# A change to a kernel

A Trainium2 kernel in Tile for eight cores. Each change is traced through the code before it is run; then its result is given, and at the end why.

## The inputs

From the reference program:

~~~python
D_MODEL = 1024
BATCH = 1
SEQ = 512
DEPTH = 1
CHUNK = 64
MIX_WIDTH = D_MODEL
ATTN_WIDTH = MIX_WIDTH // 2
ATTN_HEAD_DIM = 64
ATTN_HEADS = ATTN_WIDTH // ATTN_HEAD_DIM
ATTN_KV_HEADS = max(1, ATTN_HEADS // 4)
ATTN_GROUP = ATTN_HEADS // ATTN_KV_HEADS
WINDOW = 128
WIN_CHUNKS = WINDOW // CHUNK
DN_WIDTH = MIX_WIDTH - ATTN_WIDTH
DN_HEAD_DIM = 128
DN_HEADS = DN_WIDTH // DN_HEAD_DIM
DN_CONV_WIDTH = 4
N_EXPERTS = 32
TOP_K = 4
D_FF = D_MODEL
SWIGLU_LIMIT = 7.0
SWIGLU_ALPHA = 1.702
MOE_BLOCK = 128
NORM_EPS = 1e-6
IN_SIZES = (ATTN_HEADS * ATTN_HEAD_DIM, ATTN_KV_HEADS * ATTN_HEAD_DIM, ATTN_KV_HEADS * ATTN_HEAD_DIM,
            DN_WIDTH, DN_WIDTH, DN_WIDTH, DN_WIDTH, DN_HEADS, DN_HEADS)
IN_WIDTH = sum(IN_SIZES)
IN_SPLITS = tuple(int(s) for s in np.cumsum(IN_SIZES)[:-1])
kernel_name = "hybrid_swa_sink_gdn_moe_block"
~~~

The reference program's inputs, by name, type and shape, before any split over the cores:

~~~text
x: bfloat16 [1, 512, 1024]
norm_mix_w: bfloat16 [1, 1024]
w_in: bfloat16 [1, 1024, 2824]
attn_q_norm_w: bfloat16 [1, 64]
attn_k_norm_w: bfloat16 [1, 64]
attn_sinks: bfloat16 [1, 8]
dn_conv_w: bfloat16 [1, 4, 1536]
dn_a_log: bfloat16 [1, 4]
dn_dt_bias: bfloat16 [1, 4]
dn_out_norm_w: bfloat16 [1, 128]
w_out: bfloat16 [1, 1024, 1024]
norm_ffn_w: bfloat16 [1, 1024]
router_w: bfloat16 [1, 1024, 32]
router_b: bfloat16 [1, 32]
expert_w_gate_up: bfloat16 [1, 32, 1024, 2048]
expert_b_gate_up: bfloat16 [1, 32, 2048]
expert_w_down: bfloat16 [1, 32, 1024, 1024]
expert_b_down: bfloat16 [1, 32, 1024]
~~~

## The kernel

This version passes the check below. Parts that the changes do not touch are left out, as marked.

~~~python
from concourse import mybir, bass
BF = mybir.dt.bfloat16
F = mybir.dt.float32
I32 = mybir.dt.int32
A = mybir.AluOpType
AF = mybir.ActivationFunctionType
X = mybir.AxisListType.X
E8 = ("core_a", "core_b", "hbm")
RG = [list(range(8))]
EPS = 1e-6
C = 128
def input_shard_spec():
    return {
        "expert_w_gate_up": (None, E8, None, None),
        "expert_w_down": (None, E8, None, None),
        "expert_b_gate_up": (None, E8, None),
    }
class Arena:
    def __init__(self, pool, limit):
        self.pool, self.limit, self.held, self.names = pool, limit, [], {}
    def __call__(self, name, shape, dtype, s, e):
        if name in self.names:
            return self.pool.tile(shape, dtype, name=name, tag=name, offset=self.names[name])
        n = 1
        for d in shape[1:]:
            n *= d
        size = -(-n * mybir.dt.size(dtype) // 32) * 32
        self.place(name, size, s, e)
        return self.pool.tile(shape, dtype, name=name, tag=name, offset=self.names[name])
    def place(self, name, size, s, e):
        off = 0
        for o, z, s2, e2 in sorted(self.held):
            if s2 <= e and s <= e2 and o < off + size and off < o + z:
                off = o + z
        assert off + size <= self.limit, (name, off, size, [(q, sum(h[1] for h in self.held if h[2] <= q <= h[3])) for q in range(s, e + 1)])
        self.held.append((off, size, s, e))
        self.names[name] = off
def kernel(tc, ins, outs):
    nc = tc.nc
    V, S, G, T, P = nc.vector, nc.scalar, nc.gpsimd, nc.tensor, nc.sync
# ... lines 41 to 44 left out
    E = mybir.EngineType
    SYNC = mybir.DependencyInfo(mybir.DependencyClass.Sync, mybir.DependencyReason.DATA)
    def merge(gens, until=None):
        while gens:
            for g in list(gens):
                try:
                    next(g)
                except StopIteration:
                    gens.remove(g)
                    if g is until:
                        return
    with tc.sbuf_pool(name="sb", bufs=1) as pool, tc.psum_pool(name="pp", bufs=8) as pp:
        al = Arena(pool, 207 * 1024)
        def ps(dt=F):
            return pp.tile([128, 512] if dt == F else [128, 1024], dt, name="ps", tag="ps")
        spans = {"w00": (0, 60), "w01": (0, 60), "w10": (0, 60), "w11": (0, 52), "w20": (0, 52),
                 "w21": (30, 52), "w02": (30, 60), "w12": (30, 60), "w22": (30, 60)}
        for nm, (s0, e0) in spans.items():
            al.place(nm, 16384, s0, e0)
        for nm, kb, s0 in (
            [("acc", 8, 40), ("S1", 4, 40), ("Sg", 4, 40)]
            + [("y%d_" % e, 2, 40) for e in range(4)]
            + [("sgt%d" % e, 1, 40) for e in range(4)]
            + [("xe0", 2, 40), ("xe1", 2, 40), ("act0", 2, 50), ("act1", 2, 50), ("act2", 2, 50), ("act3", 2, 50), ("ga0", 2, 50), ("ga1", 2, 50), ("eex", 2, 50), ("up", 2, 50)]
        ):
# ... lines 70 to 72 left out
        W = al("W", [128, 8, 648], BF, 0, 10)
# ... lines 74 to 86 left out
        bdn = al("bdn", [32, 1024], BF, 0, 45)
# ... lines 88 to 93 left out
        S.dma_start(out=wmix[:], in_=ins["norm_mix_w"][0].rearrange("(p k) -> p k", k=8))
        hd = ap_ // 2
        hf = ap_ % 2
        S.dma_start(out=cw[:, 0:128], in_=cwv[:, bass.ds(hd * 128 + 512, 128)])
        S.dma_start(out=cw[:, 128:256], in_=cwv[:, bass.ds(hd * 128, 128)])
        S.dma_start(out=cw[:, 256:320], in_=cwv[:, bass.ds(hd * 128 + hf * 64 + 1024, 64)])
        S.dma_start(out=cw[:, 320:384], in_=cwv[:, bass.ds(hd * 128 + (1 - hf) * 64 + 1024, 64)])
# ... lines 101 to 106 left out
        P.dma_start(out=W[:, :, 392:520], in_=wv[:, :, bass.ds(hd * 128 + 768, 128)])
        P.dma_start(out=W[:, :, 520:584], in_=wv[:, :, bass.ds(hd * 128 + hf * 64 + 1792, 64)])
        P.dma_start(out=W[:, :, 584:648], in_=wv[:, :, bass.ds(hd * 128 + (1 - hf) * 64 + 1792, 64)])
        P.dma_start(out=W[:, :, 0:64], in_=wv[:, :, bass.ds(sp * 64, 64)])
        P.dma_start(out=W[:, :, 64:128], in_=wv[:, :, bass.ds((sp // 4) * 64 + 512, 64)])
        P.dma_start(out=W[:, :, 256:264], in_=wv[:, :, 2816:2824])
        P.dma_start(out=W[:, :, 128:192], in_=wv[:, :, bass.ds((sp // 4) * 64 + 640, 64)])
        P.dma_start(out=W[:, :, 192:256], in_=wv[:, :, bass.ds(hd * 128 + hf * 64 + 2304, 64)])
        P.dma_start(out=par[:, 0:1], in_=ins["dn_a_log"][0, bass.ds(hd, 1)].partition_broadcast(128))
        P.dma_start(out=par[:, 1:2], in_=ins["dn_dt_bias"][0, bass.ds(hd, 1)].partition_broadcast(128))
        P.dma_start(out=wqk2[:, 0:1], in_=ins["attn_q_norm_w"][0].unsqueeze(1))
        P.dma_start(out=wqk2[:, 1:2], in_=ins["attn_k_norm_w"][0].unsqueeze(1))
        P.dma_start(out=sinks[:], in_=ins["attn_sinks"][0, bass.ds(sp, 1)].partition_broadcast(128))
        P.dma_start(out=onw[:], in_=ins["dn_out_norm_w"][0, bass.ds(hf * 64, 64)].partition_broadcast(128))
        wov = ins["w_out"][0]
        P.dma_start(out=wo[0:64, :, :], in_=wov[0:512, :].rearrange("(r p) n -> p r n", p=64))
        P.dma_start(out=wo[64:128, :, :], in_=wov[512:1024, :].rearrange("(r p) n -> p r n", p=64))
        P.dma_start(out=wr[:], in_=ins["router_w"][0].rearrange("(p k) n -> p k n", k=8))
        P.dma_start(out=wffk[:], in_=ins["norm_ffn_w"][0].rearrange("(p k) -> p k", k=8))
        P.dma_start(out=wffn[:], in_=ins["norm_ffn_w"][0].partition_broadcast(64))
        P.dma_start(out=rb[:], in_=ins["router_b"][0].partition_broadcast(64))
        P.dma_start(out=xo[:], in_=x[0, bass.ds(sp * 64, 64), :])
        P.dma_start(out=bdn[:], in_=ins["expert_b_down"][0])
        P.dma_start(out=bcol[:], in_=ins["expert_b_gate_up"][0].rearrange("e (a p m) -> p (e a) m", a=2, m=8))
        wgu_d, wd_d = ins["expert_w_gate_up"], ins["expert_w_down"]
        wt = {}
        late = ((0, 2), (3, 0), (3, 1), (1, 2), (2, 2), (3, 2))
        def load_w(e, j, after=None):
            wt[e, j] = w = al(("w00", "w01", "w10")[j] if e == 3 else "w%d%d" % (e, j), [128, 8, 1024], BF, 0, 0)
            src = (
                wgu_d[0, e].rearrange("(p k) n -> p k n", k=8)[:, :, j * 1024 : (j + 1) * 1024]
                if j < 2
                else wd_d[0, e].rearrange("(p k) n -> p k n", k=8)
            )
            n = 8 if (e, j) in late else 4
            for q in range(0, 8, n):
                d = P.dma_start(out=w[:, q : q + n, :], in_=src[:, q : q + n, :])
                if after is not None:
                    tc.add_manual_dep(d.ins, after.ins.name, SYNC)
# ... lines 146 to 149 left out
        identb = al("identb", [128, 128], BF, 0, 60)
        onesf = al("onesf", [128, 128], F, 0, 60)
        onesb = al("onesb", [128, 128], BF, 0, 60)
# ... lines 153 to 165 left out
        iota1 = al("iota1", [128, C], BF, 0, 60)
# ... lines 167 to 170 left out
        G.affine_select(out=identb[:], in_=onesb[:], pattern=[[-1, 128]], compare_op=A.is_equal, fill=0.0, base=0, channel_multiplier=1)
        V.memset(onesf[:], 1.0)
        G.affine_select(out=identf[:], in_=onesf[:], pattern=[[-1, 128]], compare_op=A.is_equal, fill=0.0, base=0, channel_multiplier=1)
        G.affine_select(out=sel4[:], in_=onesb[0:4, :].unsqueeze(1).to_broadcast([4, 4, 128]),
                        pattern=[[-1, 4], [0, 128]], compare_op=A.is_equal, fill=0.0, base=0, channel_multiplier=1)
# ... lines 176 to 178 left out
        G.affine_select(out=trile[:], in_=onesf[:], pattern=[[1, 128]], compare_op=A.is_ge, fill=0.0, base=0, channel_multiplier=-1)
        G.affine_select(out=negS[:], in_=wz[:, 0:128], pattern=[[1, 128]], compare_op=A.is_gt, fill=-1e30, base=0, channel_multiplier=-1)
        G.affine_select(out=negI[:], in_=wz[:, 0:128], pattern=[[1, 128]], compare_op=A.is_ge, fill=-1e30, base=0, channel_multiplier=-1)
# ... lines 182 to 198 left out
        def rsq(o, i, n):
            p = o.shape[0]
            S.activation(o, i, AF.Ln, scale=1.0 / n, bias=epst[0:p, :])
            S.activation(o, o, AF.Exp, scale=-0.5)
        def warm(n):
            pw_ = ps()
            for _ in range(n):
                T.matmul(pw_[:], lhsT=onesb[:], rhs=wz[:], start=True, stop=True)
        def fl(ap):
            return ap.rearrange("p t c -> p (t c)")
        def bc(col4, n):
            return col4.unsqueeze(2).to_broadcast([col4.shape[0], 4, n])
# ... lines 211 to 223 left out
        def wscale(eng, c0, c1):
            eng.tensor_tensor(Wp[:, :, c0:c1], W[:, :, c0:c1], wmix[:].unsqueeze(2).to_broadcast([128, 8, c1 - c0]), A.mult)
# ... lines 226 to 231 left out
        def evac(eng, t):
            eng(xT[:, :, 128 * t : 128 * (t + 1)], pts[t][:].rearrange("p (k f) -> p k f", k=8))
        def ssq(t):
            if t != 1:
                S.activation(junk[:], x_sb[:, t, :], AF.Square, accum_out=ss[:, t : t + 1])
            else:
                V.scalar_tensor_tensor(out=junk2[:], in0=x_sb[:, t, :], scalar=1.0, in1=x_sb[:, t, :], op0=A.mult, op1=A.mult, accum_out=ss[:, t : t + 1])
# ... lines 239 to 253 left out
        def rowbc(dst, cols, mask=None):
            for t in range(4):
                d = dst[:, 128 * t : 128 * (t + 1)]
                T.matmul(d, lhsT=cols[:, t : t + 1].to_broadcast([128, 128]), rhs=identf[:], start=True, stop=mask is None)
                if mask is not None:
                    T.matmul(d, lhsT=identb[:], rhs=mask[:], start=False, stop=True)
# ... lines 260 to 270 left out
        def proj(g):
            c0 = 264 + 128 * g
            pg = ps()
            pgs.append(pg)
            for k in range(8):
                T.matmul(pg[:], lhsT=Wp[:, k, c0 : c0 + 128], rhs=xT[:, k, :], start=(k == 0), stop=(k == 7))
        def pad_(g):
            V.tensor_tensor(pads[g][:, 3:515], pgs[g][:], Rb[:], A.mult)
        def conv(g):
            pc = ps()
            for j in range(4):
                T.matmul(pc[:], lhsT=diag[:, g, j, :], rhs=pads[g][:, j : j + 512], start=(j == 0), stop=(j == 3))
            S.activation(fT[g][:], pc[:], AF.Silu)
# ... lines 284 to 291 left out
        def attn_norm(t):
            qk = tok[:, t, 0:128]
            sqa = al("sqa%d" % (t % 2), [128, 128], F, 10, 29)
            s2 = ssa[:, 2 * t : 2 * t + 2]
            V.tensor_tensor(sqa[:], qk, qk, A.mult)
            V.tensor_reduce(s2, sqa[:].rearrange("p (a d) -> p a d", a=2), axis=X, op=A.add)
            rsq(s2, s2, 64)
            V.tensor_tensor(qkn[:, t, :].rearrange("p (a d) -> p a d", a=2), qk.rearrange("p (a d) -> p a d", a=2), s2.unsqueeze(2).to_broadcast([128, 2, 64]), A.mult)
        def attn_tr(t):
            if t % 2 == 0:
                aps.append(ps())
            pq = aps[-1]
            c = 128 * (t % 2)
            T.transpose(pq[0:64, c : c + 128], qkn[:, t, 0:64], identf[:])
            T.transpose(pq[0:64, 256 + c : 384 + c], qkn[:, t, 64:128], identf[:])
            if t % 2:
                hl = slice(128 * (t - 1), 128 * (t + 1))
                V.tensor_scalar(aq[:, hl], pq[0:64, 0:256], wqk[:], None, A.mult)
                S.copy(ak[:, hl], pq[0:64, 256:512])
        def tokp(t):
            pt = ps()
            for k in range(8):
                lh = xT[:, k, 128 * t : 128 * (t + 1)]
                T.matmul(pt[:, 0:264], lhsT=lh, rhs=Wp[:, k, 0:264], start=(k == 0), stop=(k == 7), skip_group_check=True)
                if k < 7:
                    T.matmul(pt[:, 0:128], lhsT=lh, rhs=wlo[:, k, :], start=False, stop=False, skip_group_check=True)
                if k == 6:
                    lh7 = xT[:, 7, 128 * t : 128 * (t + 1)]
                    T.matmul(pt[:, 0:128], lhsT=lh7, rhs=wlo[:, 7, :], start=False, stop=False, skip_group_check=True)
            S.activation(tok[:, t, :], pt[:, 0:264], AF.Copy, scale=rs[:, t : t + 1])
# ... lines 322 to 444 left out
        def newt(n):
            return al(n, [128, 2, 128], BF, 20, 29)
        def mm2(p, lh, rh, first=True, last=True):
            for i in range(2):
                T.matmul(p[:, 128 * i : 128 * (i + 1)], lhsT=lh[:, i, :], rhs=rh[:, i, :], start=first and (last or i == 0), stop=last, skip_group_check=True)
        def mmi(p, rh):
            T.matmul(p[:, 0:256], lhsT=identb[:], rhs=fl(rh), start=False, stop=False, skip_group_check=True)
# ... lines 452 to 455 left out
            def msk(eng, dst, i):
                eng.tensor_tensor(dst, Br[:, ts, :], mB[:, i, :].unsqueeze(1).to_broadcast([128, 2, 128]), A.mult)
# ... lines 458 to 504 left out
        def attention():
# ... lines 506 to 544 left out
            PT = al("PT", [128, 4, 128], BF, 20, 29)
# ... lines 546 to 571 left out
        live = [gd, ga_]
        merge(live, gd)
        live = [solve(0), solve(1), late_decay()] + live + [ogate()]
# ... lines 575 to 579 left out
        hn = [al("hn%d" % i, [128, 4, 512], BF, 29, 49) for i in range(2)]
# ... lines 581 to 605 left out
        def finish(t0, t1):
            tt = slice(t0, t1)
            o = orr[:, tt]
            rsq(o, o, 128)
            V.tensor_tensor(gz[:, tt, :], osb[:, tt, 0:64], gz[:, tt, :], A.mult)
            V.tensor_tensor(cat[:, tt, 64:128], gz[:, tt, :], o.unsqueeze(2).to_broadcast([128, t1 - t0, 64]), A.mult)
        def flip(t0, t1):
            for t in range(t0, t1):
                T.transpose(ptr[:, 128 * t : 128 * (t + 1)], cat[:, t, :], identb[:])
            S.copy(sndv[:, 128 * t0 : 128 * t1], ptr[:, 128 * t0 : 128 * t1])
        for t in range(4):
# ... lines 617 to 627 left out
            if t < 3:
# ... lines 629 to 633 left out
                else:
                    V.scalar_tensor_tensor(out=Sbn[:], in0=Sf[:], scalar=egl[:, t : t + 1], in1=pS[:, 0:128], op0=A.mult, op1=A.add)
                if t < 2:
                    Sfn = al("Sf%d" % t, [128, 128], F, 20, 29)
                    if t == 0:
                        S.copy(Sfn[:], pS[:, 0:128])
                    else:
                        V.scalar_tensor_tensor(out=Sfn[:], in0=Sf[:], scalar=egl[:, t : t + 1], in1=pS[:, 0:128], op0=A.mult, op1=A.add)
                    Sf = Sfn
            T.matmul(po[:, 0:128], lhsT=intra[:, t, :], rhs=vn[:], start=True, stop=True)
            if t < 3:
                warm(2)
            if t == 3:
                finish(0, 3)
            if t:
                V.tensor_tensor(osb[:, t, :], po[:, 0:128], qs[:], A.add)
            else:
                S.copy(osb[:, t, :], po[:, 0:128])
            S.activation(junkb[:, 128 * t : 128 * t + 128], osb[:, t, :], AF.Square, accum_out=orr[:, t : t + 1])
            if t < 3:
                Sb = Sbn
        warm(3)
        finish(3, 4)
        flip(0, 3)
# ... lines 658 to 660 left out
        for k in range(8):
            T.matmul(pmT[k // 4][:, 64 * (k % 4) : 64 * (k % 4) + 64], lhsT=xov[:, k, :], rhs=identb[0:64, 0:64], start=(k % 4 == 0), stop=False, skip_group_check=True)
        warm(4)
        bcf = al("bcf", [128, 4, 2, 8], F, 30, 60)
        V.tensor_copy(bcf[:, :, 0, :], bcol[:].rearrange("p (e a) m -> p e a m", a=2)[:, :, 0, :])
        V.tensor_scalar(bcf[:, :, 1, :], bcol[:].rearrange("p (e a) m -> p e a m", a=2)[:, :, 1, :], 1.0, None, A.add)
        wrf = al("wrf", [128, 8, 32], F, 20, 39)
        V.tensor_tensor(wrf[:], wr[:], wffk[:].unsqueeze(2).to_broadcast([128, 8, 32]), A.mult)
# ... lines 669 to 681 left out
        def wout(k):
            g = k // 4
            for r in range(8):
                mm = T.matmul(pmT[g][:, 64 * (k % 4) : 64 * (k % 4) + 64], lhsT=wov_[:, r, k, :], rhs=rcv[:, r, :], start=False, stop=(r == 7), skip_group_check=True)
            if k % 4 == 3:
                V.tensor_copy(hT[:, 4 * g : 4 * g + 4, :].rearrange("p k f -> p (k f)"), pmT[g][:, 0:256])
                S.activation(sqT[:, 256 * g : 256 * g + 256], pmT[g][:, 0:256], AF.Square)
            return mm
        def sums(g):
            for k in range(4 * g, 4 * g + 4):
                T.matmul(plg[0:64, 0:32], lhsT=hT[:, k, :], rhs=wrf[:, k, :], start=(k == 0), stop=(k == 7))
            for k in range(4 * g, 4 * g + 4):
                T.matmul(prs[0:64, 0:1], lhsT=sqT[:, 64 * k : 64 * k + 64], rhs=onesb[:, 0:1], start=(k == 0), stop=(k == 7))
        def tokmaj(g):
            for k in range(4):
                T.transpose(pth[g][0:64, 128 * k : 128 * k + 128], hT[:, 4 * g + k, :], identf[:])
# ... lines 698 to 706 left out
        load_w(2, 1, after=first)
        rsq(rs2[:], prs[0:64, 0:1], 1024)
        warm(7)
        pay = [al("pay%d" % i, [64, 512], BF, 30, 45) for i in range(2)]
        pgt_ = al("pgt_", [64, 32], F, 30, 45)
# ... lines 712 to 715 left out
        gg = pgt_
        S.activation(hw[:], pth[0][0:64, :], AF.Copy, scale=rs2[:])
        G.tensor_tensor(pay[0][:], hw[:], wfp[:, 0:512], A.mult)
        V.scalar_tensor_tensor(out=lg[:, 0:32], in0=plg[0:64, 0:32], scalar=rs2[:], in1=rb[:], op0=A.mult, op1=A.add)
        V.max(out=m8[:], in_=lg[:, 0:32])
        V.tensor_scalar(gt[:, 0:1], m8[:, 0:1], -1.0, None, A.mult)
        S.activation(eg[:], lg[:, 0:32], AF.Exp, bias=gt[:, 0:1])
        V.memset(m8[:, 4:8], -3e38)
        V.match_replace(out=mr[:], in_to_replace=m8[:], in_values=lg[:], imm_value=3e38)
        V.scalar_tensor_tensor(out=eg[:], in0=mr[:, 0:32], scalar=3e38, in1=eg[:], op0=A.is_equal, op1=A.mult, accum_out=gt[:, 1:2])
        V.reciprocal(gt[:, 1:2], gt[:, 1:2])
        V.tensor_scalar(pgt_[:], eg[:], gt[:, 1:2], None, A.mult)
        V.scalar_tensor_tensor(out=pay[1][:], in0=pth[1][0:64, :], scalar=rs2[:], in1=wfp[:, 512:1024], op0=A.mult, op1=A.mult)
        for dst, src, i in ((gat_[:], pgt_[:], 1), (hn[0][:], pay[0][:], 2), (hn[1][:], pay[1][:], 3)):
            inc = cc.remote_dma_broadcast_einops(
                dst, src.rearrange_multi_partition("(p t) f -> p t f", t=4), remote_sem=cc.sems[i], repeat="R p t f -> S (R p) t f"
# ... lines 732 to 735 left out
        T.transpose(pgt[0:32, 0:64], gg[:], identf[0:64, 0:64])
        gT = al("gT", [32, 64], BF, 40, 45)
        S.copy(gT[:], pgt[0:32, 0:64])
        S.preload_act_table_set("sigmoid_and_others")
        warm(3)
        Gm = gat_[:, :, bass.ds(vp * 4, 4)]
        M = al("M", [128, 4, 4], BF, 40, 60)
        V.tensor_scalar(M[:], Gm, 0.0, None, A.is_gt)
        ppos = ps()
        pp3 = ppos[:, 0:16].rearrange("p (t e) -> p t e", t=4)
        for t in range(4):
            T.matmul(pp3, lhsT=trib[:], rhs=M[:, t, :].unsqueeze(1).to_broadcast([128, 4, 4]), start=(t == 0), stop=False, skip_group_check=True)
        for t in range(3):
            T.matmul(pp3[:, t + 1 : 4, :], lhsT=identb[:], rhs=M[:, t, :].unsqueeze(1).to_broadcast([128, 3 - t, 4]), start=False, stop=(t == 2), skip_group_check=True)
        pos = al("pos", [128, 4, 4], F, 40, 60)
        V.scalar_tensor_tensor(out=pos[:], in0=pp3, scalar=1.0, in1=M[:], op0=A.add, op1=A.mult)
        Gmf = al("Gmf", [128, 4, 4], F, 40, 60)
        V.tensor_copy(Gmf[:], Gm)
        warm(2)
        S1 = al("S1", [128, 4, 4, C], BF, 40, 60)
        Sg = al("Sg", [128, 4, 4, C], BF, 40, 60)
        def slots(e):
            for t in range(4):
                G.tensor_scalar(Sg[:, e, t, :], iota1[:], pos[:, t, e : e + 1], Gmf[:, t, e : e + 1], A.is_equal, A.mult)
        slots(0)
        for e in range(4):
            for t in range(4):
                V.tensor_scalar(S1[:, e, t, :], iota1[:], pos[:, t, e : e + 1], None, A.is_equal)
        acc = al("acc", [128, 4, 1024], BF, 40, 60)
        xes = [al("xe%d" % i, [128, 8, C], BF, 40, 60) for i in range(2)]
        acts = [al("act%d" % i, [128, 8, C], BF, 50, 60) for i in range(4)]
        SgT = [al("sgt%d" % e, [C, 4, 128], BF, 40, 60) for e in range(4)]
        Y = [al("y%d_" % e, [C, 1024], BF, 50, 60) for e in range(4)]
        gas = [al("ga%d" % j, [128, 4 * C], F, 50, 60) for j in range(2)]
        ex, up = al("eex", [128, 4 * C], F, 50, 60), al("up", [128, 4 * C], F, 50, 60)
        hn_d = nc.dram_tensor("hn_d", [512, 1024], BF)
        for i in range(2):
            P.dma_start(out=hn_d[:, 512 * i : 512 * i + 512].rearrange("(q t) f -> q t f", t=4), in_=hn[i][:])
        xg = Y
        idx = al("idx", [128, 4], I32, 40, 60)
        def flip_x(e, xe):
            px = ps(BF)
            v = xg[e][:].rearrange("c (k f) -> c k f", k=8)
            for k in range(8):
                T.transpose(px[:, 128 * k : 128 * (k + 1)], v[:, k, :], identb[:])
            n = 4 * C
            V.tensor_copy(xe[:, 0:4, :].rearrange("p k c -> p (k c)"), px[:, 0:n])
            S.copy(xe[:, 4:8, :].rearrange("p k c -> p (k c)"), px[:, n : 2 * n])
        def gather(e, xe, rows=lambda k, t: hn[k // 4][:, t, 128 * (k % 4) : 128 * (k % 4) + 128]):
            for hh in range(2):
                px = ps()
                for k in range(4):
                    for t in range(4):
                        mm = T.matmul(px[:, C * k : C * (k + 1)], lhsT=rows(4 * hh + k, t), rhs=S1[:, e, t, :], start=(t == 0), stop=(t == 3))
                (S.copy if hh else V.tensor_copy)(xe[:, 4 * hh : 4 * hh + 4, :].rearrange("p k c -> p (k c)"), px[:, 0 : 4 * C])
            return mm
        def gate_up(e, w, xe, act, between=lambda: None):
            wgv = w[0][:].rearrange("p k (f m) -> p k m f", m=8)
            wuv = w[1][:].rearrange("p k (f m) -> p k m f", m=8)
            for j in range(2):
                if j:
                    between()
                pgu = []
                for wv_ in (wgv, wuv):
                    pg = ps()
                    for m in range(4):
                        for k in range(8):
                            T.matmul(pg[:, C * m : C * (m + 1)], lhsT=wv_[:, k, 4 * j + m, :], rhs=xe[:, k, :], start=(k == 0), stop=(k == 7))
                    pgu.append(pg)
                ga = gas[j]
                for m in range(4):
                    cl = slice(C * m, C * m + C)
                    V.tensor_scalar(ga[:, cl], pgu[0][:, cl], bcf[:, e, 0, 4 * j + m : 4 * j + m + 1], 7.0, A.add, A.min)
                S.activation(ex[:], ga[:], AF.Sigmoid, scale=1.702)
                for m in range(4):
                    cl = slice(C * m, C * m + C)
                    V.tensor_scalar(up[:, cl], pgu[1][:, cl], bcf[:, e, 1, 4 * j + m : 4 * j + m + 1], -6.0, A.add, A.max)
                V.tensor_tensor(ga[:], ga[:], ex[:], A.mult)
                V.scalar_tensor_tensor(out=act[:, 4 * j : 4 * j + 4, :].rearrange("p m c -> p (m c)"), in0=up[:], scalar=8.0, in1=ga[:], op0=A.min, op1=A.mult)
        def flip_sg(e, sgt):
            pst = ps(BF)
            for t in range(4):
                T.transpose(pst[0:C, 128 * t : 128 * (t + 1)], Sg[:, e, t, :], identb[:])
            S.copy(sgt[:].rearrange("p t c -> p (t c)"), pst[0:C, 0:512])
        def scatter(sgt, y):
            for hh in range(2):
                sl = slice(512 * hh, 512 * hh + 512)
                for t in range(4):
                    pz = ps()
                    T.matmul(pz[:], lhsT=sgt[:, t, :], rhs=y[:, sl], start=True, stop=True)
                    V.tensor_tensor(acc[:, t, sl], pz[:], acc[:, t, sl], A.add)
        g0 = gather(0, xes[0])
        pcn = ps()
        for t in range(4):
            T.matmul(pcn[0:1, 0:4], lhsT=onesb[:, 0:1], rhs=M[:, t, :], start=(t == 0), stop=(t == 3))
        cmax = al("cmax", [1, 1], F, 40, 60)
        more = al("more", [1, 1], I32, 40, 60)
        V.tensor_reduce(cmax[:], pcn[0:1, 0:4], axis=X, op=A.max)
        V.tensor_scalar(more[:], cmax[:], float(C), None, A.is_gt)
        pix = ps()
        for e in range(1, 4):
            for t in range(4):
                T.matmul(pix[:, 2 * e : 2 * e + 2], lhsT=S1[:, e, t, :], rhs=tk[:, t, :], start=(e == 1 and t == 0), stop=(e == 3 and t == 3), skip_group_check=True)
        pid = al("pid", [128, 8], F, 40, 60)
        V.tensor_copy(pid[:, 2:8], pix[:, 2:8])
        pi3 = pid[:].rearrange("p (e u) -> p e u", u=2)
        V.tensor_tensor(idx[:, 1:4], pi3[:, 1:4, 0], pi3[:, 1:4, 1], A.add)
        pbs = [ps(), ps()]
        for hh in range(2):
            T.matmul(pbs[hh][0:64, :], lhsT=gT[:], rhs=bdn[:, 512 * hh : 512 * hh + 512], start=True, stop=True)
        id16 = al("id16", [128, 16], F, 40, 45)
        V.tensor_reduce(id16[:], identb[:].rearrange("q (r p) -> q p r", p=16), axis=X, op=A.add)
        for t in range(4):
            V.tensor_copy(selt[:].rearrange("q t (p u) -> q t p u", u=4)[:, t, :, t], id16[:])
        for i in range(2):
            S.copy(hres[:].rearrange("p (f k) -> p k f", k=8)[:, 4 * i : 4 * i + 4, :], pth[i][0:64, :].rearrange("p (k f) -> p k f", k=4))
        for hh in range(2):
            sl = slice(512 * hh, 512 * hh + 512)
            V.tensor_tensor(hres[:, sl], pbs[hh][0:64, :], hres[:, sl], A.add)
        for e in range(1, 4):
            g1 = G.indirect_dma_start(xg[e][:], None, hn_d[:, :], bass.IndirectOffsetOnAxis(ap=idx[:, e : e + 1], axis=0))
            if e == 1:
                g0 = g1
        for e in range(1, 4):
            slots(e)
        G.memset(acc[:], 0.0)
        man.__exit__(None, None, None)
        load_w(0, 2, after=g0)
        def flips(e):
            if e < 3:
                flip_x(e + 1, xes[(e + 1) % 2])
            flip_sg(e, SgT[e])
        for e in range(3):
            gate_up(e, [wt[e, 0], wt[e, 1]], xes[e % 2], acts[e], lambda: flips(e))
            if e == 0:
                load_w(3, 0, after=g0)
                load_w(3, 1, after=g0)
                load_w(1, 2, after=g0)
                load_w(2, 2, after=g0)
            if e == 1:
                load_w(3, 2)
        man = tc.manual_schedule(engines={E.PE, E.Activation, E.DVE, E.Pool})
        man.__enter__()
        gate_up(3, [wt[3, 0], wt[3, 1]], xes[1], acts[3], lambda: flips(3))
        cols = [(0, 512), (512, 768), (768, 1024)]
        np_ = len(cols)
# ... lines 882 to 885 left out
        def dn(q, e):
            l, h = cols[q]
            py = ps()
            for m in range(8):
                T.matmul(py[0:C, 0 : h - l], lhsT=acts[e][:, m, :], rhs=wt[e, 2][:, m, l:h], start=(m == 0), stop=(m == 7))
            mid = (h - l) // 2
            S.copy(Y[e][:, l : l + mid], py[0:C, 0:mid])
            V.tensor_copy(Y[e][:, l + mid : h], py[0:C, mid : h - l])
        _, (m_,) = nc.values_load_multi_w_load_instructions(
            more[:], engines=[E.PE, E.Activation, E.DVE, E.SP, E.Pool], min_val=0, max_val=1, skip_runtime_bounds_check_because="a comparison's 0 or 1"
        )
        dn(0, 0)
        with tc.If(m_ == 1, preferred_fallthrough_block=False):
            osg = S1[0:C, 1, :, :]
            oact = S1[:, 2:4, :, :].rearrange("p a t c -> p (a t) c")
            hnx, wg, wu, wdn = (al(nm, [128, 8, 1024], BF, 0, 0) for nm in ("w00", "w11", "w20", "w21"))
            bq = al("bq", [128, 4], BF, 40, 60)
            bqf = al("bqf", [128, 4], F, 40, 60)
            guv = wgu_d[0].rearrange("e (p k) (a q n) -> e q a p k n", k=8, a=2, q=4)
            dnv = wd_d[0].rearrange("e (q p c) n -> e q p c n", q=4, c=2)
            bv = ins["expert_b_gate_up"][0].rearrange("e (a q p c) -> e q a p c", a=2, q=4, c=2)
            P.dma_start(out=hnx[:, 0:4, :], in_=hn_d[:, :].rearrange("(q t) f -> q t f", t=4))
            with tc.For_i(1, 512 // C, 1):
                V.tensor_scalar(pos[:], pos[:], -float(C), None, A.add)
                with tc.For_i(0, 4, 1) as o:
                    for t in range(4):
                        V.tensor_scalar(S1[:, 0, t, :], iota1[:], pos[:, t, bass.ds(o, 1)], None, A.is_equal)
                        V.tensor_scalar(Sg[:, 0, t, :], S1[:, 0, t, :], Gmf[:, t, bass.ds(o, 1)], None, A.mult)
                    gather(0, xes[0], lambda k, t: hnx[:, t, 128 * k : 128 * k + 128])
                    flip_sg(0, osg)
                    with tc.For_i(0, 4, 1) as q:
                        for a_, w in ((0, wg), (1, wu)):
                            P.dma_start(out=w[:, :, 0:256], in_=guv[bass.ds(o, 1), bass.ds(q, 1), a_].rearrange("e q p k n -> (e q p) k n"))
                            P.dma_start(out=bq[:, 2 * a_ : 2 * a_ + 2], in_=bv[bass.ds(o, 1), bass.ds(q, 1), a_].rearrange("e q p c -> (e q p) c"))
                        P.dma_start(out=wdn[:, 0:2, :], in_=dnv[bass.ds(o, 1), bass.ds(q, 1)].rearrange("e q p c n -> (e q p) c n"))
                        V.tensor_copy(bqf[:, 0:2], bq[:, 0:2])
                        V.tensor_scalar(bqf[:, 2:4], bq[:, 2:4], 1.0, None, A.add)
                        pg = ps()
                        for a_, w in ((0, wg), (1, wu)):
                            for c in range(2):
                                for k in range(8):
                                    T.matmul(
                                        pg[:, C * (2 * a_ + c) : C * (2 * a_ + c + 1)],
                                        lhsT=w[:, k, c:256:2],
                                        rhs=xes[0][:, k, :],
                                        start=(k == 0),
                                        stop=(k == 7),
                                    )
                        ga = gas[0]
                        for c in range(2):
                            cl, cu = slice(C * c, C * c + C), slice(C * c + 2 * C, C * c + 3 * C)
                            V.tensor_scalar(ga[:, cl], pg[:, cl], bqf[:, c : c + 1], 7.0, A.add, A.min)
                            V.tensor_scalar(up[:, cl], pg[:, cu], bqf[:, 2 + c : 3 + c], -6.0, A.add, A.max)
                        h2 = slice(0, 2 * C)
                        S.activation(ex[:, h2], ga[:, h2], AF.Sigmoid, scale=1.702)
                        V.tensor_tensor(ga[:, h2], ga[:, h2], ex[:, h2], A.mult)
                        V.scalar_tensor_tensor(out=oact[:, 0:2, :].rearrange("p m c -> p (m c)"), in0=up[:, h2], scalar=8.0, in1=ga[:, h2], op0=A.min, op1=A.mult)
                        py = [ps(), ps()]
                        for hh in range(2):
                            for c in range(2):
                                T.matmul(py[hh][0:C, :], lhsT=oact[:, c, :], rhs=wdn[:, c, 512 * hh : 512 * hh + 512], start=(c == 0), stop=(c == 1))
                            S.copy(Y[1][:, 512 * hh : 512 * hh + 512], py[hh][0:C, :])
                        scatter(osg, Y[1])
        dn(0, 1)
        def scat(q):
            l, h = cols[q]
            for t in range(4):
                pz = ps()
                for e in range(4):
                    T.matmul(pz[:, 0 : h - l], lhsT=SgT[e][:, t, :], rhs=Y[e][:, l:h], start=(e == 0), stop=(e == 3))
                V.tensor_tensor(part[q][:, t, :], pz[:, 0 : h - l], acc[:, t, l:h], A.add)
        col_ = tc.collective(replica_groups=RG, shared_outs=[u[:] for u in inb + gat], sems=2 * np_)
        cc = col_.__enter__()
        def send(q):
            inc = cc.remote_dma_broadcast_einops(inb[q][:], part[q][:], remote_sem=cc.sems[q], rearrange="R (S p) t n -> S (R p) t n")
            cc.wait_inc(cc.sems[q], inc, acquire=[inb[q][:]])
        def owner(q):
            l, h = cols[q]
            pz = ps()
            for t in range(4):
                T.matmul(pz[0:64, 0 : h - l], lhsT=selt[:, t, :], rhs=inb[q][:, t, :], start=(t == 0), stop=(t == 3))
            V.tensor_tensor(fin[q][:], pz[0:64, 0 : h - l], hres[:, l:h], A.add)
            inc = cc.remote_dma_broadcast_einops(gat[q][:], fin[q][:], remote_sem=cc.sems[np_ + q], repeat="R p f -> S p R f")
            cc.wait_inc(cc.sems[np_ + q], inc, acquire=[gat[q][:]])
            P.dma_start(out=out[0].rearrange("(r p) d -> p r d", p=64)[:, :, l:h], in_=gat[q][:])
# ... lines 971 to 988 left out
~~~

## The check

Each version is built for the chip and then run in the instruction-level simulator with its race detector on. The run must end, and the outputs must be finite and agree with the reference within bounds. A version can fail by a data race, a semaphore race, a deadlock, NaN or inf, wrong values, a read of memory that it has not written, or a refusal by the build. The simulator fills memory that was never written with NaN and refuses most reads of bytes that still belong to an earlier tile. Tile gives a tile its slot at its first write; tiles of one tag take their slots in the order in which the code first writes them, while other ready work may be reordered; a deadlock over slots is found when the kernel is built. The race detector takes semaphore waits and drains, with what follows from them, as order. Queue order serves between TensorE's matmuls and transposes, except in the row-tile case below; on another engine it does not order a compute instruction's write after an earlier compute instruction's read, whatever the distance. It also counts as data races, when nothing orders them, two engines on one PSUM bank and 32-partition quadrant, reads included; two matmuls from different row tiles of one tiling mode into one bank and quadrant; and two Pool instructions in which different Q7 cores both read or both write the same 16 partitions, the cores being counted from each operand's start partition. A wait on an engine's compute instruction covers its earlier compute instructions. Most reads of SBUF or PSUM bytes last written under another tensor's name are refused, padding included.

## Change 1, to the kernel above

~~~diff
--- before.py
+++ after.py
@@ -750,17 +750,35 @@
         pos = al("pos", [128, 4, 4], F, 40, 60)
         V.scalar_tensor_tensor(out=pos[:], in0=pp3, scalar=1.0, in1=M[:], op0=A.add, op1=A.mult)
         Gmf = al("Gmf", [128, 4, 4], F, 40, 60)
+        pcn = ps()
+        for t in range(4):
+            T.matmul(pcn[0:1, 0:4], lhsT=onesb[:, 0:1], rhs=M[:, t, :], start=(t == 0), stop=(t == 3))
+        pbs = [ps(), ps()]
+        for hh in range(2):
+            T.matmul(pbs[hh][0:64, :], lhsT=gT[:], rhs=bdn[:, 512 * hh : 512 * hh + 512], start=True, stop=True)
         V.tensor_copy(Gmf[:], Gm)
-        warm(2)
         S1 = al("S1", [128, 4, 4, C], BF, 40, 60)
         Sg = al("Sg", [128, 4, 4, C], BF, 40, 60)
         def slots(e):
             for t in range(4):
                 G.tensor_scalar(Sg[:, e, t, :], iota1[:], pos[:, t, e : e + 1], Gmf[:, t, e : e + 1], A.is_equal, A.mult)
+        def picks(e):
+            for t in range(4):
+                V.tensor_scalar(S1[:, e, t, :], iota1[:], pos[:, t, e : e + 1], None, A.is_equal)
+        picks(0)
+        cmax = al("cmax", [1, 1], F, 40, 60)
+        more = al("more", [1, 1], I32, 40, 60)
+        V.tensor_reduce(cmax[:], pcn[0:1, 0:4], axis=X, op=A.max)
+        V.tensor_scalar(more[:], cmax[:], float(C), None, A.is_gt)
         slots(0)
-        for e in range(4):
-            for t in range(4):
-                V.tensor_scalar(S1[:, e, t, :], iota1[:], pos[:, t, e : e + 1], None, A.is_equal)
+        banks = []
+        def bank(dt=F):
+            if not banks:
+                return ps(dt)
+            if dt == BF:
+                return banks[0]
+            banks.append(banks.pop(1))
+            return banks[-1]
         acc = al("acc", [128, 4, 1024], BF, 40, 60)
         xes = [al("xe%d" % i, [128, 8, C], BF, 40, 60) for i in range(2)]
         acts = [al("act%d" % i, [128, 8, C], BF, 50, 60) for i in range(4)]
@@ -774,21 +792,25 @@
         xg = Y
         idx = al("idx", [128, 4], I32, 40, 60)
         def flip_x(e, xe):
-            px = ps(BF)
+            px = bank(BF)
             v = xg[e][:].rearrange("c (k f) -> c k f", k=8)
             for k in range(8):
                 T.transpose(px[:, 128 * k : 128 * (k + 1)], v[:, k, :], identb[:])
             n = 4 * C
             V.tensor_copy(xe[:, 0:4, :].rearrange("p k c -> p (k c)"), px[:, 0:n])
             S.copy(xe[:, 4:8, :].rearrange("p k c -> p (k c)"), px[:, n : 2 * n])
-        def gather(e, xe, rows=lambda k, t: hn[k // 4][:, t, 128 * (k % 4) : 128 * (k % 4) + 128]):
+        def gather(sel, xe, between=lambda: None):
             for hh in range(2):
-                px = ps()
+                px = bank()
                 for k in range(4):
                     for t in range(4):
-                        mm = T.matmul(px[:, C * k : C * (k + 1)], lhsT=rows(4 * hh + k, t), rhs=S1[:, e, t, :], start=(t == 0), stop=(t == 3))
-                (S.copy if hh else V.tensor_copy)(xe[:, 4 * hh : 4 * hh + 4, :].rearrange("p k c -> p (k c)"), px[:, 0 : 4 * C])
-            return mm
+                        T.matmul(px[:, C * k : C * (k + 1)], lhsT=hn[hh][:, t, 128 * k : 128 * k + 128], rhs=sel[:, t, :], start=(t == 0), stop=(t == 3))
+                if hh == 0:
+                    between()
+                    V.tensor_copy(xe[:, 0:4, :].rearrange("p k c -> p (k c)"), px[:, 0 : 4 * C])
+                else:
+                    V.tensor_copy(xe[:, 4:6, :].rearrange("p k c -> p (k c)"), px[:, 0 : 2 * C])
+                    S.copy(xe[:, 6:8, :].rearrange("p k c -> p (k c)"), px[:, 2 * C : 4 * C])
         def gate_up(e, w, xe, act, between=lambda: None):
             wgv = w[0][:].rearrange("p k (f m) -> p k m f", m=8)
             wuv = w[1][:].rearrange("p k (f m) -> p k m f", m=8)
@@ -797,7 +819,7 @@
                     between()
                 pgu = []
                 for wv_ in (wgv, wuv):
-                    pg = ps()
+                    pg = bank()
                     for m in range(4):
                         for k in range(8):
                             T.matmul(pg[:, C * m : C * (m + 1)], lhsT=wv_[:, k, 4 * j + m, :], rhs=xe[:, k, :], start=(k == 0), stop=(k == 7))
@@ -812,27 +834,23 @@
                     V.tensor_scalar(up[:, cl], pgu[1][:, cl], bcf[:, e, 1, 4 * j + m : 4 * j + m + 1], -6.0, A.add, A.max)
                 V.tensor_tensor(ga[:], ga[:], ex[:], A.mult)
                 V.scalar_tensor_tensor(out=act[:, 4 * j : 4 * j + 4, :].rearrange("p m c -> p (m c)"), in0=up[:], scalar=8.0, in1=ga[:], op0=A.min, op1=A.mult)
-        def flip_sg(e, sgt):
-            pst = ps(BF)
-            for t in range(4):
-                T.transpose(pst[0:C, 128 * t : 128 * (t + 1)], Sg[:, e, t, :], identb[:])
+        def flip_sg(sg, sgt):
+            pst = bank(BF)
+            for t in range(4):
+                T.transpose(pst[0:C, 128 * t : 128 * (t + 1)], sg[:, t, :], identb[:])
             S.copy(sgt[:].rearrange("p t c -> p (t c)"), pst[0:C, 0:512])
         def scatter(sgt, y):
             for hh in range(2):
                 sl = slice(512 * hh, 512 * hh + 512)
                 for t in range(4):
-                    pz = ps()
+                    pz = bank()
                     T.matmul(pz[:], lhsT=sgt[:, t, :], rhs=y[:, sl], start=True, stop=True)
                     V.tensor_tensor(acc[:, t, sl], pz[:], acc[:, t, sl], A.add)
-        g0 = gather(0, xes[0])
-        pcn = ps()
-        for t in range(4):
-            T.matmul(pcn[0:1, 0:4], lhsT=onesb[:, 0:1], rhs=M[:, t, :], start=(t == 0), stop=(t == 3))
-        cmax = al("cmax", [1, 1], F, 40, 60)
-        more = al("more", [1, 1], I32, 40, 60)
-        V.tensor_reduce(cmax[:], pcn[0:1, 0:4], axis=X, op=A.max)
-        V.tensor_scalar(more[:], cmax[:], float(C), None, A.is_gt)
-        pix = ps()
+        def picks123():
+            for e in range(1, 4):
+                picks(e)
+        gather(S1[:, 0, :, :], xes[0], picks123)
+        pix = bank()
         for e in range(1, 4):
             for t in range(4):
                 T.matmul(pix[:, 2 * e : 2 * e + 2], lhsT=S1[:, e, t, :], rhs=tk[:, t, :], start=(e == 1 and t == 0), stop=(e == 3 and t == 3), skip_group_check=True)
@@ -840,10 +858,71 @@
         V.tensor_copy(pid[:, 2:8], pix[:, 2:8])
         pi3 = pid[:].rearrange("p (e u) -> p e u", u=2)
         V.tensor_tensor(idx[:, 1:4], pi3[:, 1:4, 0], pi3[:, 1:4, 1], A.add)
-        pbs = [ps(), ps()]
-        for hh in range(2):
-            T.matmul(pbs[hh][0:64, :], lhsT=gT[:], rhs=bdn[:, 512 * hh : 512 * hh + 512], start=True, stop=True)
-        id16 = al("id16", [128, 16], F, 40, 45)
+        for e in range(1, 4):
+            g1 = G.indirect_dma_start(xg[e][:], None, hn_d[:, :], bass.IndirectOffsetOnAxis(ap=idx[:, e : e + 1], axis=0))
+            if e == 1:
+                g0 = g1
+        for e in range(1, 4):
+            slots(e)
+        G.memset(acc[:], 0.0)
+        _, (m_,) = nc.values_load_multi_w_load_instructions(
+            more[:], engines=[E.PE, E.Activation, E.DVE, E.SP, E.Pool], min_val=0, max_val=1, skip_runtime_bounds_check_because="a comparison's 0 or 1"
+        )
+        with tc.If(m_ == 1, preferred_fallthrough_block=False):
+            osel, oslg, oact, osg, ox = acts[0][:, 0:4, :], acts[0][:, 4:8, :], acts[1], SgT[3], xes[1]
+            banks += [ps(BF), ps(), ps(), ps()]
+            wg, wu = wt[1, 1][:, :, 0:256], wt[1, 1][:, :, 256:512]
+            wdn = wt[1, 1][:, 0:4, 512:1024].rearrange("p (c h) n -> p c h n", c=2)
+            oy = al("oy", [C, 1024], BF, 40, 60)
+            bq = al("bq", [128, 4], BF, 40, 60)
+            bqf = al("bqf", [128, 4], F, 40, 60)
+            guv = wgu_d[0].rearrange("e (p k) (a q n) -> e q a p k n", k=8, a=2, q=4)
+            dnv = wd_d[0].rearrange("e (q p c) n -> e q p c n", q=4, c=2)
+            bv = ins["expert_b_gate_up"][0].rearrange("e (a q p c) -> e q a p c", a=2, q=4, c=2)
+            with tc.For_i(1, 512 // C, 1):
+                V.tensor_scalar(pos[:], pos[:], -float(C), None, A.add)
+                with tc.For_i(0, 4, 1) as o:
+                    for t in range(4):
+                        V.tensor_scalar(osel[:, t, :], iota1[:], pos[:, t, bass.ds(o, 1)], None, A.is_equal)
+                        V.tensor_scalar(oslg[:, t, :], osel[:, t, :], Gmf[:, t, bass.ds(o, 1)], None, A.mult)
+                    gather(osel, ox)
+                    flip_sg(oslg, osg)
+                    with tc.For_i(0, 4, 1) as q:
+                        for a_, w in ((0, wg), (1, wu)):
+                            P.dma_start(out=w, in_=guv[bass.ds(o, 1), bass.ds(q, 1), a_].rearrange("e q p k n -> (e q p) k n"))
+                            P.dma_start(out=bq[:, 2 * a_ : 2 * a_ + 2], in_=bv[bass.ds(o, 1), bass.ds(q, 1), a_].rearrange("e q p c -> (e q p) c"))
+                        P.dma_start(out=wdn, in_=dnv[bass.ds(o, 1), bass.ds(q, 1)].rearrange("e q p c (h n) -> (e q p) c h n", h=2))
+                        V.tensor_copy(bqf[:, 0:2], bq[:, 0:2])
+                        V.tensor_scalar(bqf[:, 2:4], bq[:, 2:4], 1.0, None, A.add)
+                        pg = bank()
+                        for a_, w in ((0, wg), (1, wu)):
+                            for c in range(2):
+                                for k in range(8):
+                                    T.matmul(
+                                        pg[:, C * (2 * a_ + c) : C * (2 * a_ + c + 1)],
+                                        lhsT=w[:, k, c:256:2],
+                                        rhs=ox[:, k, :],
+                                        start=(k == 0),
+                                        stop=(k == 7),
+                                    )
+                        ga = gas[0]
+                        for c in range(2):
+                            cl, cu = slice(C * c, C * c + C), slice(C * c + 2 * C, C * c + 3 * C)
+                            V.tensor_scalar(ga[:, cl], pg[:, cl], bqf[:, c : c + 1], 7.0, A.add, A.min)
+                            V.tensor_scalar(up[:, cl], pg[:, cu], bqf[:, 2 + c : 3 + c], -6.0, A.add, A.max)
+                        h2 = slice(0, 2 * C)
+                        S.activation(ex[:, h2], ga[:, h2], AF.Sigmoid, scale=1.702)
+                        V.tensor_tensor(ga[:, h2], ga[:, h2], ex[:, h2], A.mult)
+                        V.scalar_tensor_tensor(out=oact[:, 0:2, :].rearrange("p m c -> p (m c)"), in0=up[:, h2], scalar=8.0, in1=ga[:, h2], op0=A.min, op1=A.mult)
+                        py = [bank(), bank()]
+                        for hh in range(2):
+                            for c in range(2):
+                                T.matmul(py[hh][0:C, :], lhsT=oact[:, c, :], rhs=wdn[:, c, hh, :], start=(c == 0), stop=(c == 1))
+                            S.copy(oy[:, 512 * hh : 512 * hh + 512], py[hh][0:C, :])
+                        scatter(osg, oy)
+            banks.clear()
+            P.dma_start(out=wt[1, 1][:], in_=wgu_d[0, 1].rearrange("(p k) n -> p k n", k=8)[:, :, 1024:2048])
+        id16 = al("id16", [128, 16], F, 40, 60)
         V.tensor_reduce(id16[:], identb[:].rearrange("q (r p) -> q p r", p=16), axis=X, op=A.add)
         for t in range(4):
             V.tensor_copy(selt[:].rearrange("q t (p u) -> q t p u", u=4)[:, t, :, t], id16[:])
@@ -852,19 +931,12 @@
         for hh in range(2):
             sl = slice(512 * hh, 512 * hh + 512)
             V.tensor_tensor(hres[:, sl], pbs[hh][0:64, :], hres[:, sl], A.add)
-        for e in range(1, 4):
-            g1 = G.indirect_dma_start(xg[e][:], None, hn_d[:, :], bass.IndirectOffsetOnAxis(ap=idx[:, e : e + 1], axis=0))
-            if e == 1:
-                g0 = g1
-        for e in range(1, 4):
-            slots(e)
-        G.memset(acc[:], 0.0)
         man.__exit__(None, None, None)
         load_w(0, 2, after=g0)
         def flips(e):
             if e < 3:
                 flip_x(e + 1, xes[(e + 1) % 2])
-            flip_sg(e, SgT[e])
+            flip_sg(Sg[:, e, :, :], SgT[e])
         for e in range(3):
             gate_up(e, [wt[e, 0], wt[e, 1]], xes[e % 2], acts[e], lambda: flips(e))
             if e == 0:
@@ -891,61 +963,7 @@
             mid = (h - l) // 2
             S.copy(Y[e][:, l : l + mid], py[0:C, 0:mid])
             V.tensor_copy(Y[e][:, l + mid : h], py[0:C, mid : h - l])
-        _, (m_,) = nc.values_load_multi_w_load_instructions(
-            more[:], engines=[E.PE, E.Activation, E.DVE, E.SP, E.Pool], min_val=0, max_val=1, skip_runtime_bounds_check_because="a comparison's 0 or 1"
-        )
         dn(0, 0)
-        with tc.If(m_ == 1, preferred_fallthrough_block=False):
-            osg = S1[0:C, 1, :, :]
-            oact = S1[:, 2:4, :, :].rearrange("p a t c -> p (a t) c")
-            hnx, wg, wu, wdn = (al(nm, [128, 8, 1024], BF, 0, 0) for nm in ("w00", "w11", "w20", "w21"))
-            bq = al("bq", [128, 4], BF, 40, 60)
-            bqf = al("bqf", [128, 4], F, 40, 60)
-            guv = wgu_d[0].rearrange("e (p k) (a q n) -> e q a p k n", k=8, a=2, q=4)
-            dnv = wd_d[0].rearrange("e (q p c) n -> e q p c n", q=4, c=2)
-            bv = ins["expert_b_gate_up"][0].rearrange("e (a q p c) -> e q a p c", a=2, q=4, c=2)
-            P.dma_start(out=hnx[:, 0:4, :], in_=hn_d[:, :].rearrange("(q t) f -> q t f", t=4))
-            with tc.For_i(1, 512 // C, 1):
-                V.tensor_scalar(pos[:], pos[:], -float(C), None, A.add)
-                with tc.For_i(0, 4, 1) as o:
-                    for t in range(4):
-                        V.tensor_scalar(S1[:, 0, t, :], iota1[:], pos[:, t, bass.ds(o, 1)], None, A.is_equal)
-                        V.tensor_scalar(Sg[:, 0, t, :], S1[:, 0, t, :], Gmf[:, t, bass.ds(o, 1)], None, A.mult)
-                    gather(0, xes[0], lambda k, t: hnx[:, t, 128 * k : 128 * k + 128])
-                    flip_sg(0, osg)
-                    with tc.For_i(0, 4, 1) as q:
-                        for a_, w in ((0, wg), (1, wu)):
-                            P.dma_start(out=w[:, :, 0:256], in_=guv[bass.ds(o, 1), bass.ds(q, 1), a_].rearrange("e q p k n -> (e q p) k n"))
-                            P.dma_start(out=bq[:, 2 * a_ : 2 * a_ + 2], in_=bv[bass.ds(o, 1), bass.ds(q, 1), a_].rearrange("e q p c -> (e q p) c"))
-                        P.dma_start(out=wdn[:, 0:2, :], in_=dnv[bass.ds(o, 1), bass.ds(q, 1)].rearrange("e q p c n -> (e q p) c n"))
-                        V.tensor_copy(bqf[:, 0:2], bq[:, 0:2])
-                        V.tensor_scalar(bqf[:, 2:4], bq[:, 2:4], 1.0, None, A.add)
-                        pg = ps()
-                        for a_, w in ((0, wg), (1, wu)):
-                            for c in range(2):
-                                for k in range(8):
-                                    T.matmul(
-                                        pg[:, C * (2 * a_ + c) : C * (2 * a_ + c + 1)],
-                                        lhsT=w[:, k, c:256:2],
-                                        rhs=xes[0][:, k, :],
-                                        start=(k == 0),
-                                        stop=(k == 7),
-                                    )
-                        ga = gas[0]
-                        for c in range(2):
-                            cl, cu = slice(C * c, C * c + C), slice(C * c + 2 * C, C * c + 3 * C)
-                            V.tensor_scalar(ga[:, cl], pg[:, cl], bqf[:, c : c + 1], 7.0, A.add, A.min)
-                            V.tensor_scalar(up[:, cl], pg[:, cu], bqf[:, 2 + c : 3 + c], -6.0, A.add, A.max)
-                        h2 = slice(0, 2 * C)
-                        S.activation(ex[:, h2], ga[:, h2], AF.Sigmoid, scale=1.702)
-                        V.tensor_tensor(ga[:, h2], ga[:, h2], ex[:, h2], A.mult)
-                        V.scalar_tensor_tensor(out=oact[:, 0:2, :].rearrange("p m c -> p (m c)"), in0=up[:, h2], scalar=8.0, in1=ga[:, h2], op0=A.min, op1=A.mult)
-                        py = [ps(), ps()]
-                        for hh in range(2):
-                            for c in range(2):
-                                T.matmul(py[hh][0:C, :], lhsT=oact[:, c, :], rhs=wdn[:, c, 512 * hh : 512 * hh + 512], start=(c == 0), stop=(c == 1))
-                            S.copy(Y[1][:, 512 * hh : 512 * hh + 512], py[hh][0:C, :])
-                        scatter(osg, Y[1])
         dn(0, 1)
         def scat(q):
             l, h = cols[q]
~~~

### Trace

1. The diff in order.
 - `pcn` and `pbs` matmuls move up; `warm(2)` goes. Three PSUM tiles of tag `ps`.
 - `picks(e)` writes `S1`; `cmax`, `more` move up. `bank()` rotates over the list `banks`.
 - `flip_x`, `gather`, `gate_up`, `flip_sg`, `scatter` take `bank()`; `gather` now reads `hn[hh]` and a passed selector.
 - `pix`, the indirect DMAs, `slots(1..3)`, `memset(acc)` now precede the `If`.
 - The `If` moves ahead of `gate_up(0)`. Scratch: `acts[0]`, `acts[1]`, `SgT[3]`, `xes[1]`, `gas[0]`, `ex`, `up`, new `oy`, parts of `wt[1, 1]`, which is reloaded afterwards.
 - `id16` lifetime 40..45 becomes 40..60. The old `If` with `hnx` goes.

2. PSUM slots: do the tiles live across the `If` exceed 8? `pth[0]`, `pth[1]` are read later by `S.copy(hres...)`, and `pbs[0]`, `pbs[1]` by the `hres` add: 4. `banks += [ps(BF), ps(), ps(), ps()]` gives 4 more, total 8. `ppos` ends at `pos`, `pgt` at `gT`, `pcn` at `cmax`, `pix` at `pid`, the `px` of `gather` at its copies, all earlier. The count fits exactly.

3. Bank rotation. The F banks are entries 1, 2, 3. `gather` takes 1, 2; `pg` takes 3; `py` takes 1, 2; `scatter` takes 3, 1, 2, 3, 1, 2, 3, 1. Is a bank overwritten before its reader? Each rewrite is a write to the same tile after a tracked read, so Tile places the wait. `py` holds two different banks, and the first scatter uses the third. `flip_sg` uses entry 0, of dtype BF with 1024 columns, for 512 of them. After the block `banks.clear()` returns `bank()` to `ps`. Nothing fails here.

4. `picks` and `gather`. `picks(0)` writes `S1[:, 0]` for t = 0..3 before the first matmul. `picks123()` comes between the first half's matmuls and its copy, all on DVE; the `pix` matmuls read `S1[:, e]` for e = 1..3 afterwards. Tracked dependencies order both. `pcn` reads `M`, and `pbs` reads `gT` and `bdn`, all written before. `more` is written before the values load.

5. `pos` is decremented in the `If`. Are there later readers? `slots(1)`..`slots(3)` and all `picks` stand before it, so none remain. `acc` is cleared by `G.memset(acc[:], 0.0)` before `scatter` adds to it. `Sg` stays intact because `oslg` is `acts[0][:, 4:8]`.

6. `wt[1, 1]`: `wg` is columns 0:256, `wu` 256:512, and `wdn` rows 0:4 of columns 512:1024, disjoint. `wdn` as `p c h n` takes c = 2, h = 2, n = 512, matching the DRAM view. The final DMA restores columns 1024:2048 of expert 1, the j = 1 half, before `gate_up(1)` reads it. The values agree.

7. Arena lifetimes: which bytes does the scratch occupy? `place` lets two names share bytes when their spans do not meet. The nine weights take 0..144K: at the times 40..50 all are held, `w11`, `w20`, `w21` until 52. Then come `acc` 144K, `S1` 152K, `Sg` 156K, `y0_`..`y3_` 160K, `sgt0`..`sgt3` 168K, `xe0` 172K, `xe1` 174K, ending at 176K. The names starting at 50 follow: `act0` 176K, `act1` 178K, `act2` 180K, `act3` 182K, `ga0` 184K, `ga1` 186K, `eex` 188K, `up` 190K, ending at 192K. The end time of these names stands in left-out lines; their `al` calls give 60.

8. Where does `hn` go? It is `al("hn%d" % i, [128, 4, 512], BF, 29, 49)`, 4096 bytes each. It meets every weight and every name starting at 40, so it cannot lie below 176K. It does not meet names starting at 50, so 176K..192K is open to it, less other residents such as `bdn`, span 0..45, 2048 bytes. First fit puts `bdn` near 176K and the two `hn` next, about 178K..186K. The exact offsets depend on left-out allocations.

9. Can `hn` in that window miss the scratch? The scratch uses 176K..180K, 184K..186K and 188K..192K. Only 180K..184K and 186K..188K are untouched, so at most one 4 KiB `hn` tile could miss it and the other must overlap. Missing altogether would need `hn` above 192K, where 15 KiB remain for the long-lived constants; that would need the window to be nearly full at times 29..49.

10. Did the old code meet this? There `hn` was last read by `gather(0, xes[0])` and the copies to `hn_d`, before any `act` or `ga` write. The old `If` reread the rows through `hnx` from `hn_d`, so spans 29..49 and 50..60 held. Now `gather(osel, ox)` reads `hn[hh]` inside the `o` loop, in the same body that writes `acts[0]`, `oact`, `ga`, `up` and `ex`. The declared spans no longer describe the use.

11. First trip, o = 0: `osel` writes `acts[0]`, `gather` reads `hn`, then `ga` and `oact` are written. Trip o = 1 reads `hn` again. If `hn` lies over `ga0` or `act1`, their first write needs the bytes that `hn` holds, and `hn` is released only after all its accessors, the reads of later trips among them. The write sits inside the loop and the release can only follow it. For an overlap with `act0` the write even precedes the read in the body. The slot wait thus has no way to be met, and the build finds such a cycle whether or not the branch is taken.

12. The change of `id16` from 45 to 60 fits this layout: a name ending at 45 may share the bytes of `act*`, of which `act0` and `act1` are now first written earlier. `hn` received no such change. `gT` and `bdn` also end at 45, but their last readers (`pbs`) were moved before the `If`, so they close.

13. Space: `oy` adds 2048 bytes and `id16` 64 bytes over longer times. The total cannot be formed with lines left out, and the growth is small.

14. Weighing. PSUM count, bank rotation, `pos`, `acc` and the weight reload close. The strong suspicion is `hn` (29..49) read in a loop that writes tiles of span 50..60 over its bytes. It would show first at the build as a slot deadlock; if the builder let the reuse through, a later trip would read another tile's bytes. The offset of `hn` rests on first fit with some allocations unseen, so a pass remains possible; its riskiest access would be `gather(osel, ox)` reading `hn`, closed only if `hn` were placed above 192K. The forecast is a deadlock.

Verdict before the run: it deadlocks (chance of passing: 34 in 100).

### Result

The version deadlocked.

~~~text
concourse.bass_interp.DeadlockException: Deadlock detected!
Tile ga0_1232 (needed by I-1414, BassTileLoopBlock from kernel.py::890) is waiting for a slot of tag 'ga0' (without tag= or offset=, a tile's tag is its name) of pool 'sb' (bufs=1); live tiles on the bytes of that tag's free slots: hn0_894.
If tiles on the same bytes must be live at the same time, give one of them other bytes, for example with offset= or a larger ring window.
Core 0, ins I-2753, BassTileRelease from test.py::544 deadlocked waiting for instruction I-1493, InstTensorTensor from kernel.py::848 to complete in instruction I-2753
Core 0, ins I-2754, BassTileRelease from test.py::544 deadlocked waiting for instruction I-1489, InstTensorTensor from kernel.py::848 to complete in instruction I-2754
Core 0 deadlocked waiting for tile slot ga0_1232 (space=SB, bytes=262144, tag=Some("ga0_sb_100")) in instruction I-1414
~~~

## Trying a fix

Step 11 found it: the message's `ga0_1232`, needed by loop block I-1414, waits for bytes that `hn0_894` holds while `gather(osel, ox)` still reads it. `acts[0]`, `acts[1]`, `ex` and `up` carry the same risk, so all loop scratch must come from spans that meet 29..49.

~~~diff
--- before.py
+++ after.py
@@ -870,9 +870,10 @@
         )
         with tc.If(m_ == 1, preferred_fallthrough_block=False):
-            osel, oslg, oact, osg, ox = acts[0][:, 0:4, :], acts[0][:, 4:8, :], acts[1], SgT[3], xes[1]
+            osel, oslg, oact, osg, ox = S1[:, 0, :, :], S1[:, 1, :, :], S1[:, 2, :, :], SgT[3], xes[1]
             banks += [ps(BF), ps(), ps(), ps()]
             wg, wu = wt[1, 1][:, :, 0:256], wt[1, 1][:, :, 256:512]
             wdn = wt[1, 1][:, 0:4, 512:1024].rearrange("p (c h) n -> p c h n", c=2)
-            oy = al("oy", [C, 1024], BF, 40, 60)
+            oy = Y[0]
+            og = al("og", [128, 4 * C], F, 40, 60)
             bq = al("bq", [128, 4], BF, 40, 60)
             bqf = al("bqf", [128, 4], F, 40, 60)
@@ -906,13 +907,14 @@
                                         stop=(k == 7),
                                     )
-                        ga = gas[0]
+                        oga, oup = slice(0, 2 * C), slice(2 * C, 4 * C)
                         for c in range(2):
-                            cl, cu = slice(C * c, C * c + C), slice(C * c + 2 * C, C * c + 3 * C)
-                            V.tensor_scalar(ga[:, cl], pg[:, cl], bqf[:, c : c + 1], 7.0, A.add, A.min)
-                            V.tensor_scalar(up[:, cl], pg[:, cu], bqf[:, 2 + c : 3 + c], -6.0, A.add, A.max)
-                        h2 = slice(0, 2 * C)
-                        S.activation(ex[:, h2], ga[:, h2], AF.Sigmoid, scale=1.702)
-                        V.tensor_tensor(ga[:, h2], ga[:, h2], ex[:, h2], A.mult)
-                        V.scalar_tensor_tensor(out=oact[:, 0:2, :].rearrange("p m c -> p (m c)"), in0=up[:, h2], scalar=8.0, in1=ga[:, h2], op0=A.min, op1=A.mult)
+                            cl = slice(C * c, C * c + C)
+                            V.tensor_scalar(og[:, cl], pg[:, cl], bqf[:, c : c + 1], 7.0, A.add, A.min)
+                        S.activation(og[:, oup], og[:, oga], AF.Sigmoid, scale=1.702)
+                        V.tensor_tensor(og[:, oga], og[:, oga], og[:, oup], A.mult)
+                        for c in range(2):
+                            cu = slice(C * c + 2 * C, C * c + 3 * C)
+                            V.tensor_scalar(og[:, cu], pg[:, cu], bqf[:, 2 + c : 3 + c], -6.0, A.add, A.max)
+                        V.scalar_tensor_tensor(out=oact[:, 0:2, :].rearrange("p m c -> p (m c)"), in0=og[:, oup], scalar=8.0, in1=og[:, oga], op0=A.min, op1=A.mult)
                         py = [bank(), bank()]
                         for hh in range(2):
~~~

`S1` is dead after the `pix` matmuls and `Y[0]` is unused before `dn(0, 0)`, and both are placed from 40, clear of `hn`. `og` takes the 2048 bytes that `oy` took, so the space total stays the same. The sigmoid and the up half share columns in turn, with tracked waits. `ga0` and the activations are now first written after the block. A slot cycle elsewhere, or over PSUM with its exact count of 8, could still show. Chance of passing: 70 in 100.

The patched version passed the check.

The run confirms that the slot cycle is gone and that the check finds no second fault behind it; the patched version was not run on a chip. The patch cures the fault, keeps the early `If`, and gives up computing the up half before the sigmoid in the loop. "all loop scratch must come from spans that meet 29..49" is too strong: a later span is safe where its bytes miss `hn`. Moving `osel`, `oslg` and `oact` was not tested alone.

## Why change 1 failed

The message gives the first half of the deciding rule: a tile gets its slot only when no live tile holds those bytes. The second half follows from the code: `hn`, written before the `o` loop and read on each of its trips, stays live through that loop, while `ga0` is first written inside it. In the passing kernel the `If` read the rows through `hnx`, reloaded from `hn_d`, and `gate_up(0)` wrote `gas[0]` only after the last read of `hn`. The failing version stopped at the build.

On a chip. The build stops while the instructions are being ordered, so no program exists and nothing reaches a chip.

The trace in hindsight. Steps 10 and 11 decided it. Step 8's "about 178K..186K" does not fit `hn0` at the front of that range: by step 7's sums `ga0` is at 184K..186K, and a 4 KiB `hn0` touching it starts above 180K. Step 8 rested on left-out allocations. Step 14's "closed only if `hn` were placed above 192K" is too narrow if it means both tiles: step 9 left 180K..184K free for one, so one there and the other above 192K would also have missed the scratch. The result settles the overlap for `hn0` and `ga0`; the patched version moved every scratch tile of span 50..60 out of the loop at once, so it does not show which others overlapped `hn`.

To carry over. When a change puts a tile's last read after the first write of another tile, compare their declared arena spans; disjoint spans may mean shared bytes and a slot that is never freed. In a `tc.For_i` loop, a tile written before it and read in it counts as read after every write in the body.
